# A change to a kernel

A Trainium2 kernel in raw Bass. Each change is traced through the code before it is run; then its result is given, and at the end why.

## The inputs

From the reference program:

~~~python
D_MODEL = 1024
BATCH = 1
SEQ = 512
DEPTH = 2
PLE_DIM = 256
MLA_HEADS = 8
MLA_NOPE = 64
MLA_ROPE = 32
MLA_V = 64
MLA_QK = MLA_NOPE + MLA_ROPE
MLA_Q_LORA = 384
MLA_KV_LORA = 128
ROPE_THETA = 10000.0
Q_BLOCK = 128
FNET_GROUPS = 4
GQA_Q_HEADS = 8
GQA_KV_HEADS = 2
GQA_GROUP = GQA_Q_HEADS // GQA_KV_HEADS
GQA_HEAD_DIM = 64
WINDOW = 128
WIN_BLOCK = 128
FFN_DIM = -(-8 * D_MODEL // (3 * 256)) * 256
RMS_EPS = 1e-6
IN_SPLITS = (MLA_Q_LORA, MLA_KV_LORA, MLA_ROPE,
             GQA_Q_HEADS * GQA_HEAD_DIM, GQA_KV_HEADS * GQA_HEAD_DIM, GQA_KV_HEADS * GQA_HEAD_DIM,
             D_MODEL, D_MODEL, D_MODEL)
IN_COLS = sum(IN_SPLITS)
HEAD_DIM = 64
A_HEADS = 8
B_HEADS = 4
DILATED_CONFIGS = ((128, 1), (512, 4), (2048, 16))
MAX_WINDOW = 2048
A_WIDTH = A_HEADS * HEAD_DIM
B_QK_WIDTH = B_HEADS * 2 * HEAD_DIM
B_V_WIDTH = B_HEADS * 2 * HEAD_DIM
ATTN_IN = 3 * A_WIDTH + 2 * B_QK_WIDTH + B_V_WIDTH
ATTN_OUT = A_WIDTH + B_V_WIDTH
LRU_WIDTH = D_MODEL
def setup_inputs(seed=0):
    out = dict(first_inputs(seed))
    for name, value in second_inputs(seed + 1).items():
        if name != "x":
            out[name + "_2"] = value
    return out
def setup_inputs(seed=0):
    import zlib
    import numpy as np
    out = dict(_drawn_inputs(seed))
    spreads = {}
    factors = {'mla_q_norm': 4.023,
     'gqa_sink': 5.316,
     'attn_norm_2': 6.695,
     'a_q_norm_2': 8.0,
     'a_k_norm_2': 8.0,
     'b_q_norm_2': 8.0,
     'b_k_norm_2': 8.0,
     'b_sub_norm_2': 8.0,
     'b_lam_q1_2': 7.848,
     'b_lam_k1_2': 8.0,
     'rec_norm_2': 8.0,
     'rec_conv_b_2': 5.307,
     'rec_gate_a_b_2': 58.297,
     'rec_gate_x_b_2': 56.971,
     'ffn_norm_2': 5.825,
     'ffn_conv_b_2': 8.0}
    for name, (base, spread) in spreads.items():
        noise = np.random.default_rng([zlib.crc32(name.encode()), seed]).standard_normal(out[name].shape)
        drawn = base * np.exp(spread * noise) if base else spread * noise
        out[name] = __import__('jax').numpy.asarray(drawn.astype(out[name].dtype))
    for name, factor in factors.items():
        out[name] = (out[name] * factor).astype(out[name].dtype)
    return out
~~~

## The kernel

This version passes the check below. Parts that the changes do not touch are left out, as marked.

~~~python
from contextlib import ExitStack
import numpy as np
import concourse.bass as bass
from concourse import mybir
P = 128
SEQ = 512
ST = SEQ // P
DM = 1024
DT = DM // P
LAYERS = 2
FFN1 = 2816
FT1 = FFN1 // P
FFN2 = 3 * DM
FT2 = FFN2 // P
MLA_H, MLA_QK, MLA_NOPE, MLA_ROPE, MLA_V = 8, 96, 64, 32, 64
# ... lines 16 to 19 left out
DIL_H, DIFF_H = 8, 4
# ... lines 21 to 27 left out
FGROUP = 256
# ... lines 29 to 60 left out
SLOTS = 4
SPLIT_BY_DVE = (11, 12, 14, 15)
BLOCKS = 8
AHEAD = 3
BANKS = 4
SUM_AT, SPREAD_AT = 3, 6
# ... lines 67 to 72 stand in the diff
ALU = mybir.AluOpType
ACT = mybir.ActivationFunctionType
AXX = mybir.AxisListType.X
def column_plan():
    at, n = {}, 0
# ... lines 78 to 87 left out
    for name, tiles in names:
        at[name] = n
# ... lines 90 to 95 stand in the diff
        for k in range(0, rows, DM):
            u.append((name, l, k, min(DM, rows - k), c, P))
    def gates_and_branch(name, l, rows, gate, tiles=range(DT)):
# ... lines 99 to 101 left out
    for l in range(LAYERS):
# ... lines 103 to 119 left out
        for n in range(DT):
            product("w_ffn_down", l, FFN1, n * P)
        u.append(("w_ple_proj", l, 0, PLE, 0, 4 * P))
# ... lines 123 to 133 stand in the diff
                u.append(("attn_w_in_2 by heads", 0, k, 2 * P, QK_CHUNKS.index(c), SEQ))
            else:
                u.append(("attn_w_in_2", 0, k, 2 * P, (2 if c == CHUNK_VA else 5) * SEQ, SEQ))
# ... lines 137 to 147 left out
    conv_ffn(1)
    return u
UNITS = unit_list()
# ... lines 151 to 156 stand in the diff
                 gain=None, n=0, stat=False, y=None, gy=None, t=0, made=None, kt=0, first=False, last=False, op=0, mode=None,
                 heads=0, comps=1, out=None, l=0, proj=None, rope=None, qk=None, att=None, res=None, norm=None, taps=0, ahead=None, put_off=False, last_square=None):
        self.kind, self.reps, self.units, self.tiles, self.per = kind, reps, units, tiles, per
        self.u0, self.t0, self.base = u0, t0, base
        self.rb, self.width, self.where = rb, width, where
        self.src, self.dst, self.gain, self.n, self.stat = src, dst, gain, n, stat
        self.y, self.gy, self.t, self.made, self.kt = y, gy, t, made, kt
        self.first, self.last, self.op, self.mode, self.heads, self.comps = first, last, op, mode, heads, comps
        self.out, self.l, self.proj, self.rope, self.qk, self.att = out, l, proj, rope, qk, att
        self.norm, self.taps, self.ahead, self.put_off = norm, taps, ahead, put_off
        self.late, self.res, self.late_copy = False, res, None
        self.tables, self.halves, self.begun, self.cq, self.op_hi = None, False, False, None, 0
        self.rows, self.second, self.last_square = None, None, last_square
    def at(self, signal, k, r=0):
        return self.base.get(signal, 0) + r * self.per.get(signal, 0) + k
    def unit(self, j, r=0):
        return self.u0 + r * self.units + j
    def bank(self, k):
        if self.kind in HOSTS:
            k %= BANKS - 1
        return (self.t0 + k) % BANKS
    def use(self, k, r=0):
        if self.kind in HOSTS:
            n = BANKS - 1
            return (self.t0 + k % n) // BANKS + k // n
        return (self.t0 + k) // BANKS + r * (self.tiles // BANKS)
# ... lines 183 to 187 left out
def plan():
    steps, count = [], {}
    at = [0, 0]
    def add(kind, reps=1, units=0, tiles=0, per=(), **opt):
        st = Stage(kind, reps, units, tiles, dict(per), u0=at[0], t0=at[1], base=dict(count), **opt)
        at[0] += reps * units
        at[1] += reps * tiles
        for k, v in st.per.items():
            count[k] = count.get(k, 0) + reps * v
        steps.append(st)
        return st
    def norm(rb, width, where="now", ahead=None, last=None):
        per = {k: 1 for k in ("norm_summed", "mean_square_ready", "factors_ready")}
# ... lines 201 to 210 left out
    def operand(src, dst, gain, n, stat, y=None, gy=None, t=0, made=None, ahead=None):
        per = {"operand_hi_ready": n, "operand_ready": n}
# ... lines 213 to 222 left out
    def branch(kt, src, first, last, op=None, norms=(), reps=4, t=0):
        op, per = need(kt) if op is None else op, {"gate_ready": 2} | ({} if first else {"product_ready": 2})
# ... lines 225 to 227 left out
    def out_y(src, kt, y, op=None):
# ... lines 229 to 231 left out
    def residual(src, kt, gain):
        n, op = -(-kt // BLOCKS), need(kt)
        per = {}
        if gain:
            add("zero", per={"sum_cleared": 1})
            per = {"operand_hi_ready": 4, "operand_ready": 4, "square_ready": 4, "square_added": 4}
        return add("residual", 2, 4 * n, 4, per, kt=kt, src=src, gain=gain, op=op)
    def attention(mode, groups, out, **opt):
        pairs, host = groups * ST, opt["made"]
        n = 2 * pairs
        per = {k: n for k in ("scores_ready", "exp_ready", "probs_turned", "turned_copied", "probs_ready")}
# ... lines 243 to 248 left out
        per = {k: 2 * (diff + dil) for k in ("scores_ready", "exp_ready", "scores_read")}
# ... lines 250 to 258 left out
    for l in range(LAYERS):
# ... lines 260 to 281 left out
        heads = add("mla_heads", units=5, tiles=16, per={"part_multiplied": 4 + 7, "rope_scaled": 1}, op=need_cq, made=cq)
        bm = add("branch_mla", units=2 * (DT - 2), tiles=16, per={"gate_ready": DT - 2, "product_ready": DT - 2}, kt=GQA_H // 2, src="OC", op=need_oc, t=2)
        attention("mla", MLA_H // 2, "OA", l=l, rope=rp, made=bm)
        bm.att.qk, heads.att = heads, bm.att
# ... lines 286 to 288 left out
        rows = add("ple_in", per={"operand_hi_ready": 2, "operand_ready": 2}, made=load)
        need_rows = need(2)
        out_y("MG", DT, "YH", op).rows = rows
        second = add("ple_first", units=1, tiles=4, per={"ple_projected": 3}, op=need_rows, t=4, put_off=True)
        second.norm = norm("Y", DM, "woven")
# ... lines 294 to 296 left out
        if l == LAYERS - 1:
            tables2 = add("tables2_load", per={"tables_loaded": 32})
# ... lines 299 to 303 left out
        first = add("ple_first", units=1, tiles=4, per={"ple_projected": 3}, op=need_rows, put_off=True)
        first.norm = norm("Y", DM, "woven")
# ... lines 306 to 308 left out
        ple = add("ple", units=DT, tiles=DT, per={"product_ready": DT, "square_ready": DT, "square_added": DT - 1, "gate_half_ready": 1, "product_half_ready": 1, "square_half_ready": 1}, op=need(DT), made=first, put_off=True)
        ple.op_hi, ple.second = op_hi, second
# ... lines 311 to 318 left out
    v.res.halves = True
    def conv_ffn(l, gain):
# ... lines 321 to 329 stand in the diff
    add("zero_u", per={"zeros_set": 1}, taps=4)
    add("recurrent", units=2 + 2 * DT, tiles=4 * DT,
        per={"conv_begun": DT, "conv_tap_added": 3 * DT, "part_multiplied": 14, "gate_ready": DT, "decay_ready": DT, "tanh_ready": DT, "decay_squared": DT, "decay_rest_ready": DT, "root_ready": DT,
             "gated_input_ready": DT, "scan_input_ready": DT, "scan_done": DT, "product_ready": DT, "operand_hi_ready": 2 * DT, "operand_ready": 2 * DT},
# ... lines 334 to 340 stand in the diff
def build(nc, wall, wnyq, xin, pin, posi, posc, cols, consts, gmask, dft, dftc, dil, lamv, out_):
    with ExitStack() as ctx:
# ... lines 343 to 351 left out
        def sem(name):
            return ctx.enter_context(nc.semaphore(name))
        MX, NM = place("MX", [P, 8]), place("NM", [P, 8])
        X = place("X", [P, DT, SEQ])
        h_at = base[0]
        HH, HL = place("HH", [P, DT, SEQ], F32R), place("HL", [P, DT, SEQ], F32R)
        YH = place("YH", [P, DT, SEQ], at=h_at + 16 * KB)
        w_at = base[0]
        WRAW = place("WRAW", [P, SLOTS, BLOCKS * P])
        WLO = place("WLO", [P, SLOTS, BLOCKS * P], F32R, at=w_at)
        WHI = place("WHI", [P, SLOTS, BLOCKS * P], F32R)
        SG = place("SG", [P, 4, SEQ])
        SQ, TM = place("SQ", [P, 2, SEQ]), place("TM", [P, 2, SEQ])
# ... lines 365 to 390 left out
        def work(name, shape, at, dt=F32):
            return place(name, shape, dt, at=s_at + int(at * KB))
# ... lines 393 to 403 left out
        PT, PTG, BT = work("PT", [P, 4, SEQ], 28), work("PTG", [P, 4, SEQ], 40), work("BT", [P, 2, ST, 3 * P], 28)
# ... lines 405 to 414 left out
        F1H, F1L = work("F1H", [P, FT1, SEQ], 0, F32R), work("F1L", [P, FT1, SEQ], 44, F32R)
# ... lines 416 to 419 left out
        HQ, SGY = work("HQ", [P, 16, SEQ], 64), work("SGY", [P, 2, SEQ], 96)
        BT2, UB1 = place("BT2", [P, 4, SEQ], at=o_at + 6 * KB), place("UB1", [P, SEQ], at=o_at + 14 * KB)
# ... lines 422 to 435 stand in the diff
        turn_ps, stat_ps = ps[6:8], ps[7]
        conv_ps = ps[4:8]
        update_ps = ps[4:7]
# ... lines 439 to 444 stand in the diff
        const_in = sem("const_in")
        ld, pos_in, turn_in = sem("ld"), sem("pos_in"), sem("turn_in")
        cst = sem("cst")
        S = {}
# ... lines 449 to 452 left out
        for st in STEPS:
            for name in st.per:
                sig(name)
        def repeat(e, st, body, peel=0):
            for r in range(min(peel, st.reps)):
                body(r)
            left = st.reps - peel
            if left == 1:
                body(st.reps - 1)
            elif left > 1:
                with e.Fori(peel, st.reps) as r:
                    body(r)
        def tile_of(t, A):
            return A[:, t, :] if isinstance(t, int) else A[:, bass.ds(t, 1), :].rearrange("p o s -> p (o s)")
        def col(name, t=0):
            c = COL[name] + t
            return COLS[:, c:c + 1] if isinstance(c, int) else COLS[:, bass.ds(c, 1)]
# ... lines 470 to 495 left out
        def probs_at(st, q, c=None):
# ... lines 497 to 585 left out
        def output_ahead_of(st):
            return next(s for s in reversed(STEPS[:STEPS.index(st)]) if s.kind == "out_y")
        def fifth_low_by_dve(st):
# ... lines 589 to 594 stand in the diff
            return x.rearrange("p (n e) -> p e n", e=2)
# ... lines 596 to 622 left out
        def _(pe):
            def weights(u):
                if isinstance(u, int) and u == 0:
                    pe.wait_ge(first_lo, 1)
                else:
                    pe.wait_ge(wt_lo, u)
            def three(out_, w_at, x_hi, x_lo, first, last):
                pe.matmul(out_, WHI[w_at], x_hi, start=first, stop=False)
                pe.matmul(out_, WHI[w_at], x_lo, start=False, stop=False)
                return pe.matmul(out_, WLO[w_at], x_hi, start=False, stop=last)
# ... lines 633 to 1042 left out
            def opening_fast(st):
# ... lines 1044 to 1054 left out
                            mm.then_inc(unit_used, 1)
                for j in range(2, 4):
# ... lines 1057 to 1068 stand in the diff
                for m in range(CHUNK_STEPS, STEPS_QKV):
                    j, s = divmod(m, ST)
# ... lines 1071 to 1203 left out
            def ple_first(st):
# ... lines 1205 to 1212 left out
            def ple(st):
# ... lines 1214 to 1216 left out
            def recurrent(st):
# ... lines 1218 to 1233 left out
                gates(11, 18, 4)
# ... lines 1235 to 1241 stand in the diff
                    norm(st)
                elif st.kind in does:
                    does[st.kind](st)
        @block.scalar
        def _(act):
            def split_early(n):
                s = n % SLOTS
                act.wait_ge(raw[s], 16 * (n // SLOTS + 1))
                act.activation(WHI[:, s, :], WRAW[:, s, :], ACT.Copy).then_inc(wt_hi, 1)
            def split_of(st, j, r=0):
                n = st.unit(j) + AHEAD
# ... lines 1253 to 1258 stand in the diff
                    act.activation(WHI[:, s, :], WF[:, f % FOLDED, :], ACT.Copy).then_inc(wt_hi, 1)
                    return
# ... lines 1261 to 1266 stand in the diff
                act.activation(SQ[:, i % 2 if slot is None else slot, :], src, ACT.Square)\
                   .then_inc(S[done] if isinstance(done, str) else done, 1)
            def init(st):
                act.dma_start(CONST[:, :], consts).then_inc(const_in, 16)
                act.dma_start(COLS[:, 0:DT], cols[:, 0:DT]).then_inc(gain_in, 16)
# ... lines 1272 to 1523 left out
            def residual(st):
                n = st.units // 4
                def body(r):
                    for j in range(st.units):
                        k = j // n
                        if j % n == n - 1 and st.gain:
                            act.wait_ge(bank_free[st.bank(k)], st.use(k, r) + 1)
                            act.wait_ge(S["square_added"], st.at("square_added", k - 1, r))
                            t = r * 4 + k
                            act.activation(tile_of(t, HH), tile_of(t, X), ACT.Copy, scale=col(st.gain, t)).then_inc(S["operand_hi_ready"], 1)
                            act.activation(SQ[:, k % 2, :], tile_of(t, X), ACT.Square).then_inc(S["square_ready"], 1)
                        else:
                            act.wait_ge(unit_used, st.unit(j, r))
                        split_of(st, j, r)
                        if j % n == n - 1 and STEPS[-1].made is st:
                            act.wait_ge(bank_free[st.bank(k)], st.use(k, r) + 1)
                            act.dma_start(out_[r * 4 + k], X[:, r * 4 + k, :]).then_inc(S["output_stored"], 16)
                repeat(act, st, body, 0 if st.u0 + st.reps * st.units + AHEAD < NU and not st.halves else st.reps)
# ... lines 1542 to 1552 left out
                            act.activation(tile_of(r * 2 + j // 2, F1H), TM[:, j // 2, :], ACT.Copy).then_inc(S["operand_hi_ready"], 1)
# ... lines 1554 to 1642 left out
                        act.activation(O2H[:, out_tile(g), :], out_bank(att, g)[:, :], ACT.Copy).then_inc(S["operand_hi_ready"], 1)
# ... lines 1644 to 1664 left out
            def out_hi(st, h):
                act.wait_ge(S["out_scaled"], st.at("out_scaled", h + 1))
                act.activation(O2H[:, out_tile(h), :], UB[h % 2][:, :], ACT.Copy).then_inc(S["operand_hi_ready"], 1)
            def conv_tail(st, k, r, w, bias, taps):
                act.wait_ge(bank_free[st.bank(k)], st.use(k, r) + 1)
                act.activation(conv_ps[k][:, :], U[:, k, taps - 1:taps - 1 + SEQ], ACT.Identity, scale=w, bias=bias).then_inc(S["conv_begun"], 1)
            def conv_ffn(st):
                def body(r):
                    for j in range(4):
                        t = r * 2 + j // 2 + (FT2 if j % 2 else 0)
                        conv_tail(st, j, r, col(f"ffn_conv_w_2{st.l}_2", t), col(f"ffn_conv_b_2{st.l}", t), 3)
                        split_of(st, j, r)
                        if j % 2 == 0:
                            act.wait_ge(S["conv_tap_added"], st.at("conv_tap_added", 2 * j + 2, r))
# ... lines 1679 to 1686 stand in the diff
                    act.wait_ge(bank_free[st.bank(k)], st.use(k) + 1)
                    act.activation(conv_ps[t % 4][:, :], U[:, t % 4, 3:3 + SEQ], ACT.Identity, scale=col("rec_conv_w_20_3", t),
                                   bias=col("rec_conv_b_20", t)).then_inc(S["conv_begun"], 1)
                def conv_hi(t):
                    act.wait_ge(S["conv_tap_added"], st.at("conv_tap_added", 3 * t + 3))
# ... lines 1692 to 1772 left out
            def finish(st):
# ... lines 1774 to 1780 stand in the diff
                    does[st.kind](st)
        @block.vector
        def _(dve):
# ... lines 1784 to 1791 left out
            def angles(st):
                n = 0
                def step(ins):
                    nonlocal n
                    ins.then_inc(S["table_stepped"], 1)
                    n += 1
                    dve.wait_ge(S["table_stepped"], st.at("table_stepped", n))
# ... lines 1799 to 1844 left out
                            dve.scalar_tensor_tensor(lo[:, t, :], x, col(st.gain, i - 1), h, ALU.mult, ALU.subtract).then_inc(S["operand_ready"], 1)
                        else:
                            dve.tensor_tensor(lo[:, t, :], x, h, ALU.subtract).then_inc(S["operand_ready"], 1)
# ... lines 1848 to 1876 left out
            def add_square(st, k, r, slot):
                dve.wait_ge(S["square_added"], st.at("square_added", k, r))
                dve.wait_ge(S["sum_cleared"], st.at("sum_cleared", 1 if first_of(st) else 0))
                dve.tensor_tensor(ACC[:, :], ACC[:, :], SQ[:, slot, :], ALU.add).then_inc(S["square_added"], 1)
            def remainder(st, dst, src, k, r, gain=None):
                hi, lo = dst
                dve.wait_ge(S["operand_hi_ready"], st.at("operand_hi_ready", k, r))
                if gain is None:
                    dve.tensor_tensor(lo, src, hi.bitcast(F32), ALU.subtract).then_inc(S["operand_ready"], 1)
                else:
                    dve.scalar_tensor_tensor(lo, src, gain, hi.bitcast(F32), ALU.mult, ALU.subtract).then_inc(S["operand_ready"], 1)
# ... lines 1888 to 1908 left out
                    dve.scalar_tensor_tensor(PG[:, 0, s - 2, groups, :], late, RC["X"][:, s:s + 1], early_, ALU.mult, ALU.add)\
                       .then_inc(S["tokens_folded"], 1)
                    dve.scalar_tensor_tensor(early_, late, RC["X"][:, s:s + 1], early_, ALU.mult, ALU.subtract).then_inc(bank_free[st.bank(k)], 1)
# ... lines 1912 to 1940 left out
                        dve.scalar_tensor_tensor(MG[:, n - 1, :], GT[:, :], 1.0, MG[:, n - 1, :], ALU.add, ALU.mult).then_inc(S["product_ready"], 1)
# ... lines 1942 to 1994 left out
                        dve.scalar_tensor_tensor(MG[:, t, :], TM[:, 0, :], 0.5, MG[:, t, :], ALU.mult, ALU.add).then_inc(S["product_ready"], 1)
# ... lines 1996 to 2026 left out
                        dve.tensor_tensor(tile_of(t, MG), tile_of(t, MG), TM[:, j // 2, :], ALU.add).then_inc(S["product_ready"], 1)
# ... lines 2028 to 2162 left out
            def residual(st):
                n = st.units // 4
                def body(r):
                    for k in range(4):
                        t = r * 4 + k
                        dve.wait_ge(unit_used, st.unit(n * k + n - 1, r) + 1)
                        dve.tensor_tensor(tile_of(t, X), tile_of(t, X), ps[st.bank(k)][:, :], ALU.add).then_inc(bank_free[st.bank(k)], 1)
                        if st.gain:
                            remainder(st, (tile_of(t, HH), tile_of(t, HL)), tile_of(t, X), k + 1, r, col(st.gain, t))
                            dve.wait_ge(S["square_ready"], st.at("square_ready", k + 1, r))
                            add_square(st, k, r, k % 2)
                repeat(dve, st, body)
# ... lines 2175 to 2186 left out
                        dve.tensor_tensor(TM[:, k, :], TM[:, k, :], SG[:, k, :], ALU.mult).then_inc(S["product_ready"], 1)
# ... lines 2188 to 2192 left out
                    dve.tensor_tensor(POL[:, t, :], PT_IN[:, t, :], POH[:, t, :].bitcast(F32), ALU.subtract).then_inc(S["operand_ready"], 1)
# ... lines 2194 to 2208 left out
                        dve.tensor_tensor(YP[:, n, late], ple_at(n)[:, late], SG[:, n % 4, late], ALU.mult).then_inc(S["product_ready"], 1)
                        return
                    dve.tensor_tensor(YP[:, n, :], ple_at(n), SG[:, n % 4, :], ALU.mult).then_inc(S["product_ready"], 1)
# ... lines 2212 to 2229 left out
                def step(ins):
                    nonlocal n
                    ins.then_inc(S["decay_stepped"], 1)
                    n += 1
                    dve.wait_ge(S["decay_stepped"], st.at("decay_stepped", n))
# ... lines 2235 to 2338 left out
            def conv(st, k, r, dst, w, taps):
# ... lines 2340 to 2342 left out
                for m in range(n):
                    d = dst if m == n - 1 else src
                    dve.scalar_tensor_tensor(d, U[:, k, n - 1 - m:n - 1 - m + SEQ], w(n - 1 - m), src, ALU.mult, ALU.add)\
                       .then_inc(S["conv_tap_added"], 1)
                    if m < n - 1:
                        dve.wait_ge(S["conv_tap_added"], st.at("conv_tap_added", n * k + m + 1, r))
            def conv_ffn(st):
                dve.wait_ge(S["factor_rows_ready"], st.at("factor_rows_ready", 0))
                dve.wait_ge(S["zeros_set"], st.at("zeros_set", 0))
                def body(r):
# ... lines 2353 to 2358 stand in the diff
                        if j % 2:
# ... lines 2360 to 2367 stand in the diff
                    dve.wait_ge(unit_used, st.unit(j) + 1)
                    scaled(st, k, 0, U[:, t % 4, 3:3 + SEQ])
                def conv_of(t):
                    dve.wait_ge(S["conv_begun"], st.at("conv_begun", t + 1))
# ... lines 2372 to 2398 left out
                def product(n):
                    dve.wait_ge(S["scan_done"], st.at("scan_done", n + 1))
                    dve.wait_ge(S["gate_ready"], st.at("gate_ready", n + 1))
                    dve.tensor_tensor(gate_at(n), gate_at(n), RT[:, n, :], ALU.mult).then_inc(S["product_ready"], 1)
# ... lines 2403 to 2456 left out
                out_lo(DT - 1)
# ... lines 2458 to 2464 stand in the diff
        @block.gpsimd
        def _(pool):
            def remainder_of(st, j, r=0):
                n = st.unit(j) + AHEAD
# ... lines 2469 to 2480 stand in the diff
                pool.memset(WNRAW[:, :], 0.0).then_inc(S["nyquist_cleared"], 1)
                pool.memset(NY[:, :].bitcast(F32), 0.0).then_inc(S["nyquist_cleared"], 1)
            def remainder_early(n):
                pool.wait_ge(wt_hi, n + 1)
                pool.tensor_tensor(WLO[:, n % SLOTS, :], WRAW[:, n % SLOTS, :], WHI[:, n % SLOTS, :].bitcast(F32), ALU.subtract)\
                    .then_inc(wt_lo, 1)
            def units(st):
                def body(r):
                    for j in range(st.units):
# ... lines 2490 to 2495 left out
                        if st.kind == "recurrent" and j - 1 in SPLIT_BY_DVE:
                            pool.wait_ge(wt_lo, st.unit(j) + AHEAD - 1)
                        if j == 0 and st.kind == "branch" and isinstance(r, int) and r == 0:
                            pool.wait_ge(wt_lo, st.unit(j) + AHEAD - 1)
# ... lines 2500 to 2506 stand in the diff
                    pool.memset(ACC[:, :], 0.0).then_inc(S["sum_cleared"], 1)
                    pool.wait_ge(S["sum_cleared"], st.at("sum_cleared", 1))
# ... lines 2509 to 2513 left out
                        pool.tensor_tensor(ACC[:, :], ACC[:, :], SQ[:, i % 2, :], ALU.add).then_inc(S["square_added"], 1)
# ... lines 2515 to 2530 left out
            def bias_of(st, n):
# ... lines 2532 to 2535 left out
                slot = bias_at(DIFF_H + n // 2, n % 2)
# ... lines 2537 to 2613 left out
def packed_weights(inputs):
# ... lines 2615 to 2621 stand in the diff
            a = a[:, c0:c0 + cols].reshape(FGROUPS, FGROUP, cols)
            both = np.concatenate([a[:, :P], a[:, (FGROUP - np.arange(P)) % FGROUP]])
# ... lines 2624 to 2638 left out
def packed_columns(inputs):
    cols = np.zeros((P, N_COLS), np.float32)
# ... lines 2641 to 2670 left out
    scale = np.where(half % 2 == 0, 1.0, -1.0) / np.sqrt(SEQ * FGROUP)
# ... lines 2672 to 2696 left out
    build(nc, out_=y, **aps)
    got = run_bass_kernel_spmd(nc, [arrays], core_ids=[0])
    return np.ascontiguousarray(got.results[0]["y"].reshape(DM, SEQ).T).reshape(1, SEQ, DM)
~~~

## The check

Each version is built for the chip and then run in the instruction-level simulator with its race detector on. The run must end, and the outputs must be finite and agree with the reference within bounds. A version can fail by a data race, a semaphore race, a deadlock, NaN or inf, wrong values, a read of memory that it has not written, or a refusal by the build. The simulator fills memory that was never written with NaN and refuses most reads of bytes that still belong to an earlier tile. The race detector takes semaphore waits and drains, with what follows from them, as order. Queue order serves between TensorE's matmuls and transposes, except in the row-tile case below; on another engine it does not order a compute instruction's write after an earlier compute instruction's read, whatever the distance. It also counts as data races, when nothing orders them, two engines on one PSUM bank and 32-partition quadrant, reads included; two matmuls from different row tiles of one tiling mode into one bank and quadrant; and two Pool instructions in which different Q7 cores both read or both write the same 16 partitions, the cores being counted from each operand's start partition. A wait on an engine's compute instruction covers its earlier compute instructions. Most reads of SBUF or PSUM bytes last written under another tensor's name are refused, padding included.

## Change 1, to the kernel above

~~~diff
--- before.py
+++ after.py
@@ -67,6 +67,15 @@
 WARM = 7
 UNREAD = 0
 LINE = 128
+CHUNKS = ((0, 4), (4, 4), (8, 4))
+HALF = SEQ // 2
+EXTRA = 4
+PAIR_STEPS = 7
+A21, A11, A12, A22 = range(4)
+S1, S2, S4 = range(3)
+B11, B12, B21, B22, T1, T3, T2, T4 = range(8)
+PRODUCTS = ((0, "slot", A11, B11), (2, "slot", A12, B21), (4, "slot", A22, T4), (6, "slot", A21, T3),
+            (5, "extra", S1, T1), (1, "extra", S2, T2), (3, "extra", S4, B22))
 F32 = mybir.dt.float32
 F32R = mybir.dt.float32r
 I32 = mybir.dt.int32
@@ -90,6 +99,9 @@
         n += tiles
     return at, n
 COL, N_COLS = column_plan()
+def pair_order(pairs, blocks):
+    first = [(p, b) for b in range(blocks) for p in range(2)]
+    return first + [(p, b) for p in range(2, pairs) for b in range(blocks)]
 def unit_list():
     u = []
     def product(name, l, rows, c):
@@ -123,11 +135,16 @@
         for n in range(DT):
             product("w_ple_gate", l, DM, n * P)
     def conv_ffn(l):
-        for n in range(FT2):
-            product("ffn_w_up_2", l, DM, n * P)
-            product("ffn_w_up_2", l, DM, FFN2 + n * P)
-        for n in range(DT):
-            product("ffn_w_down_2", l, FFN2, n * P)
+        for k0, m in CHUNKS:
+            last = 2 * (k0 + m) == FT2
+            for n in range(2 * k0, 2 * (k0 + m)):
+                product("ffn_w_up_2", l, DM, n * P)
+                product("ffn_w_up_2", l, DM, FFN2 + n * P)
+            for p, b in pair_order(DT // 2 - last, m // 2):
+                u.append(("ffn_w_down_2 paired", l, k0 + 2 * b, 2, 2 * p * P, 2 * P))
+            if last:
+                for n in range(DT - 2, DT):
+                    u.append(("ffn_w_down_2", l, 2 * k0 * P, 2 * m * P, n * P, P))
     for c in range(6):
         for k in range(0, DM, 2 * P):
             if c in QK_CHUNKS:
@@ -151,6 +168,7 @@
 NU = len(UNITS)
 FOLD_UNITS = [n for n, unit in enumerate(UNITS) if unit[0] == "w_branch_b mirrored"]
 FOLDS = {n: f for f, n in enumerate(FOLD_UNITS)}
+PAIRED = {n: q for q, n in enumerate(n for n, unit in enumerate(UNITS) if unit[0].endswith(" paired"))}
 HOSTS = ("fourier_branch", "branch_mla")
 class Stage:
     def __init__(self, kind, reps, units, tiles, per, *, u0, t0, base, rb=None, width=0, where=None, src=None, dst=None,
@@ -321,9 +339,18 @@
         op = need(DT)
         n = norm("X", DM, "inner", ahead=3)
         add("zero_u", per={"zeros_set": 1}, taps=3)
-        add("conv_ffn", FT2 // 2, 4, 4, {"conv_begun": 4, "conv_tap_added": 8, "gate_ready": 2, "product_ready": 2, "operand_hi_ready": 2, "operand_ready": 2}, l=l, op=op, norm=n)
-        if gain:
-            residual("F2", FT2, gain)
+        for k0, m in CHUNKS:
+            last = 2 * (k0 + m) == FT2
+            up = add("conv_ffn", m, 4, 4, {"conv_begun": 4, "conv_tap_added": 8, "gate_ready": 2, "product_ready": 2, "operand_hi_ready": 3, "operand_ready": 3, "mixed": 3},
+                     l=l, op=op, norm=n if k0 == 0 else None)
+            pairs = DT // 2 - last
+            per = {"first_copied": pairs, "pair_step": PAIR_STEPS * pairs}
+            if last:
+                per |= {"tail_added": 2}
+            if last and gain:
+                add("zero", per={"sum_cleared": 1})
+                per |= {"operand_hi_ready": DT, "operand_ready": DT, "square_ready": DT, "square_added": DT}
+            add("down", 1, pairs * m // 2 + 2 * last, 8, per, made=up, heads=pairs, last=last, gain=gain)
     conv_ffn(0, "rec_norm_20")
     op = need(DT)
     n = norm("X", DM, "inner", ahead=3)
@@ -334,7 +361,6 @@
         op=op, norm=n)
     residual("RO", DT, "ffn_norm_21").late = True
     conv_ffn(1, None)
-    residual("F2", FT2, None)
     add("finish", per={"output_stored": 16 * DT}, made=steps[-1])
     return steps
 STEPS = plan()
@@ -422,14 +448,15 @@
         UB = (RBX, UB1)
         VQ, FQ = work("VQ", [P, P], 100), work("FQ", [P, P], 100.5)
         O2H, O2L = work("O2H", [P, DT, SEQ], 64, F32R), work("O2L", [P, DT, SEQ], 80, F32R)
-        F2H, F2L = work("F2H", [P, FT2, SEQ], 0, F32R), work("F2L", [P, FT2, SEQ], 48, F32R)
+        FTH, FTL = work("FTH", [P, 16, SEQ], 0, F32R), work("FTL", [P, 16, SEQ], 32, F32R)
+        XRAW, XLO, XHI = work("XRAW", [P, EXTRA, 3 * 2 * P], 64), work("XLO", [P, EXTRA, 3 * 2 * P], 64, F32R), work("XHI", [P, EXTRA, 3 * 2 * P], 76, F32R)
         GG, XR = work("GG", [P, DT, SEQ], 0), work("XR", [P, DT, SEQ], 16)
         XRH, XRL = work("XRH", [P, DT, SEQ], 32, F32R), work("XRL", [P, DT, SEQ], 48, F32R)
         RT, IT = work("RT", [P, DT, SEQ], 64), work("IT", [P, DT, SEQ], 80)
         DECAY = work("DECAY", [P, DT, SEQ], 32)
         ROH, ROL = work("ROH", [P, DT, SEQ], 16, F32R), work("ROL", [P, DT, SEQ], 48, F32R)
         pair = {"H": (HH, HL), "OB": (OBH, OBL), "OC": (OCH, OCL), "OA": (OAH, OAL), "MG": (MGH, MGL), "CQ": (CQH, CQL),
-                "F1": (F1H, F1L), "O2": (O2H, O2L), "F2": (F2H, F2L), "RO": (ROH, ROL)}
+                "F1": (F1H, F1L), "O2": (O2H, O2L), "RO": (ROH, ROL)}
         source = {"X": X, "CQ": CQ, "YH": YH, "YP": YP}
         RB = {"X": RBX, "Q": RBQ, "K": RBK}
         ps = [ctx.enter_context(nc.psum_tensor(f"ps{b}", [P, SEQ], F32)) for b in range(8)]
@@ -439,6 +466,7 @@
         raw = [sem(f"raw{s}") for s in range(SLOTS)]
         wt_hi, wt_lo, first_lo = sem("wt_hi"), sem("wt_lo"), sem("first_lo")
         unit_used = sem("unit_used")
+        weights_summed, slot_hi = sem("weights_summed"), sem("slot_hi")
         bank_free = [sem(f"bank_free{b}") for b in range(BANKS)]
         x_in = [sem(f"x_in{h}") for h in range(len(X_PIECES))]
         gain_in = sem("gain_in")
@@ -589,6 +617,23 @@
             return st.ahead is not None and st.where == "inner" and st.ahead >= SLOTS + 1
         def first_of(st):
             return st.made is not None and st.made.kind == "init"
+        def halves(x):
+            return x.rearrange("p a s -> p (a s)").rearrange("p (n c) -> p n c", c=HALF)
+        def mixed_rows(r):
+            return FTH[:, 4 * r + 2:4 * r + 4, :], FTL[:, 4 * r + 2:4 * r + 4, :]
+        def blocks_of(st):
+            return -(-st.made.reps // 2)
+        def order_of(st):
+            return pair_order(st.heads, blocks_of(st))
+        def ended_at(st, j):
+            if not 0 <= j < st.heads * blocks_of(st):
+                return None
+            p, b = order_of(st)[j]
+            return p if b == blocks_of(st) - 1 else None
+        def pair_bank(p, b):
+            return 4 * (p % 2) + b
+        def sum_of(e, i):
+            return XRAW[:, e, i * 2 * P:(i + 1) * 2 * P]
         def gate_at(n):
             return GG[:, n, :] if n < 2 else conv_ps[n % 4][:, :]
         def by_frequency(x):
@@ -1057,12 +1102,50 @@
                     tile(st, j, j, 0, pair["H"], DT)
             def loop_h(st):
                 def body(r):
-                    if isinstance(r, int) and r == 0:
+                    if isinstance(r, int) and r == 0 and st.norm is not None:
                         (opening_fast if st.kind == "conv_ffn" else opening_slow)(st)
                         return
                     for j in range(4):
                         tile(st, j, j, r, pair["H"], DT)
-                repeat(pe, st, body, 1)
+                repeat(pe, st, body, st.reps if st.kind == "conv_ffn" else 1)
+            def down(st):
+                up, blocks = st.made, blocks_of(st)
+                if st.at("pair_step", 0) > 0:
+                    pe.wait_ge(S["pair_step"], st.at("pair_step", 0))
+                for j, (p, b) in enumerate(order_of(st)):
+                    if b == 0 and p == 0:
+                        for k in range(4):
+                            pe.wait_ge(bank_free[st.bank(k)], st.use(k))
+                    if b == 0 and p >= 2:
+                        pe.wait_ge(S["pair_step"], st.at("pair_step", PAIR_STEPS * (p - 1)))
+                    weights(st.unit(j))
+                    s, e = st.unit(j) % SLOTS, PAIRED[st.unit(j)] % EXTRA
+                    for i in range(2):
+                        k = 2 * b + i
+                        if p == 0:
+                            pe.wait_ge(S["operand_ready"], up.at("operand_ready", 3, k))
+                        for h, home, block_, x in PRODUCTS:
+                            at = slice((2 * block_ + i) * P, (2 * block_ + i + 1) * P)
+                            w_hi, w_lo = (WHI[:, s, at], WLO[:, s, at]) if home == "slot" else (XHI[:, e, at], XLO[:, e, at])
+                            row, cols_ = 4 * k + x // 2, slice(x % 2 * HALF, (x % 2 + 1) * HALF)
+                            o = ps[pair_bank(p, h // 2)][:, h % 2 * HALF:(h % 2 + 1) * HALF]
+                            first = k == 0 and h in (0, 2, 4, 6)
+                            last = k == 2 * blocks - 1
+                            pe.matmul(o, w_hi, FTH[:, row, cols_], start=first, stop=False, skip_group_check=True)
+                            pe.matmul(o, w_hi, FTL[:, row, cols_], start=False, stop=False, skip_group_check=True)
+                            mm = pe.matmul(o, w_lo, FTH[:, row, cols_], start=False, stop=last, skip_group_check=True)
+                    mm.then_inc(unit_used, 1)
+                if st.last:
+                    down_tail(st, len(order_of(st)))
+            def down_tail(st, j0):
+                pe.wait_ge(S["pair_step"], st.at("pair_step", 2 * PAIR_STEPS))
+                for n in range(2):
+                    weights(st.unit(j0 + n))
+                    s, kt = st.unit(j0 + n) % SLOTS, 2 * st.made.reps
+                    for i in range(kt):
+                        row = 4 * (i // 2) + i % 2
+                        mm = three(ps[4 + n][:, :], (slice(None), s, slice(i * P, i * P + P)), FTH[:, row, :], FTL[:, row, :], i == 0, i == kt - 1)
+                    mm.then_inc(unit_used, 1)
             def qkv(st):
                 att = st.att
                 opening_rows(st)
@@ -1235,7 +1318,7 @@
                 for j in range(12, 18):
                     tile(st, j, j + 14, 0, pair["H"], DT)
             does = dict(init=init, fourier=fourier, fourier_branch=fourier_branch, branch=branch, branch_mla=branch_mla, proj=proj, mla_heads=mla_heads, rope=rope,
-                        out_y=out_y, residual=out_y, swiglu=loop_h, conv_ffn=loop_h, qkv=qkv, ple_first=ple_first, ple=ple,
+                        out_y=out_y, residual=out_y, swiglu=loop_h, conv_ffn=loop_h, down=down, qkv=qkv, ple_first=ple_first, ple=ple,
                         recurrent=recurrent)
             for st in STEPS:
                 if st.kind == "norm" and st.where == "now":
@@ -1253,6 +1336,9 @@
                 s = n % SLOTS
                 if isinstance(r, int) and (n + r * st.units >= NU or n + r * st.units in EARLY):
                     return
+                if isinstance(r, int) and n + r * st.units in PAIRED:
+                    split_paired(n + r * st.units)
+                    return
                 if isinstance(r, int) and n + r * st.units in FOLDS:
                     f = FOLDS[n + r * st.units]
                     act.wait_ge(S["weights_folded"], 2 * f + 2)
@@ -1261,6 +1347,13 @@
                 act.wait_ge(raw[s], 16 * (n // SLOTS + 1) + r * (16 * (st.units // SLOTS)) if st.units % SLOTS == 0
                             else 16 * (n // SLOTS + 1))
                 act.activation(WHI[:, s, :], WRAW[:, s, :], ACT.Copy).then_inc(wt_hi, 1)
+            def split_paired(n):
+                s, q = n % SLOTS, PAIRED[n]
+                act.wait_ge(raw[s], 16 * (n // SLOTS + 1))
+                act.wait_ge(weights_summed, 4 * q + 2)
+                act.activation(WHI[:, s, :], WRAW[:, s, :], ACT.Copy).then_inc(slot_hi, 1)
+                act.wait_ge(weights_summed, 4 * q + 4)
+                act.activation(XHI[:, q % EXTRA, :], XRAW[:, q % EXTRA, :], ACT.Copy).then_inc(wt_hi, 1)
             def square(st, src, i, r=0, done="square_ready", slot=None):
                 if st.at("square_added", i - 1) > 0:
                     act.wait_ge(S["square_added"], st.at("square_added", i - 1, r))
@@ -1679,8 +1772,37 @@
                             act.activation(SG[:, j, :], conv_ps[j][:, :], ACT.Gelu_apprx_tanh).then_inc(S["gate_ready"], 1)
                         else:
                             act.wait_ge(S["product_ready"], st.at("product_ready", 1 + j // 2, r))
-                            act.activation(tile_of(r * 2 + j // 2, F2H), SG[:, j, :], ACT.Copy).then_inc(S["operand_hi_ready"], 1)
-                repeat(act, st, body, 1)
+                            act.activation(FTH[:, 4 * r + j // 2, :], SG[:, j, :], ACT.Copy).then_inc(S["operand_hi_ready"], 1)
+                    act.wait_ge(S["mixed"], st.at("mixed", 3, r))
+                    act.activation(mixed_rows(r)[0], TM[:, :, :], ACT.Copy).then_inc(S["operand_hi_ready"], 1)
+                repeat(act, st, body, st.reps)
+            def down(st):
+                for j in range(st.units):
+                    split_of(st, j)
+                    if st.last and ended_at(st, j - 1) is not None:
+                        for t in range(2):
+                            finished(st, 2 * ended_at(st, j - 1) + t)
+                    if st.last and j == st.units - 1:
+                        finished(st, DT - 2)
+                    p = ended_at(st, j)
+                    if p is not None:
+                        act.wait_ge(unit_used, st.unit(j) + 1)
+                        if p:
+                            act.wait_ge(S["pair_step"], st.at("pair_step", PAIR_STEPS * p))
+                        act.activation(TM[:, 0, 0:HALF], ps[pair_bank(p, 0)][:, 0:HALF], ACT.Copy).then_inc(S["first_copied"], 1)
+                if st.last:
+                    finished(st, DT - 1)
+            def finished(st, t):
+                if t < DT - 2:
+                    act.wait_ge(S["pair_step"], st.at("pair_step", PAIR_STEPS * (t // 2 + 1)))
+                else:
+                    act.wait_ge(S["tail_added"], st.at("tail_added", t - DT + 3))
+                if st.gain:
+                    act.activation(HH[:, t, :], X[:, t, :], ACT.Copy, scale=col(st.gain, t)).then_inc(S["operand_hi_ready"], 1)
+                    act.wait_ge(S["square_added"], st.at("square_added", t - 1))
+                    act.activation(SQ[:, t % 2, :], X[:, t, :], ACT.Square).then_inc(S["square_ready"], 1)
+                if STEPS[-1].made is st:
+                    act.dma_start(out_[t], X[:, t, :]).then_inc(S["output_stored"], 16)
             def recurrent(st):
                 def conv_begun(t):
                     k = t if t < 4 else 9 + t
@@ -1774,7 +1896,7 @@
                 act.wait_ge(S["output_stored"], st.at("output_stored", 16 * DT))
             does = dict(init=init, operand=operand, norm=norm, fourier=fourier, fourier_branch=fourier_branch, branch=branch, branch_mla=branch_mla, proj=proj, mla_heads=mla_heads,
                         rope=rope, out_y=out_y, residual=residual, swiglu=swiglu, ple_load=ple_load, ple_first=ple_first,
-                        ple=ple, tables2_load=tables2_load, tables2=tables2, qkv=qkv, conv_ffn=conv_ffn,
+                        ple=ple, tables2_load=tables2_load, tables2=tables2, qkv=qkv, conv_ffn=conv_ffn, down=down,
                         recurrent=recurrent, finish=finish)
             for st in STEPS:
                 if st.kind in does:
@@ -2353,6 +2475,7 @@
                     for j in range(4):
                         t = r * 2 + j // 2
                         c = t + (FT2 if j % 2 else 0)
+                        sums_of(st, j, r)
                         dve.wait_ge(unit_used, st.unit(j, r) + 1)
                         scaled(st, j, r, U[:, j, 2:2 + SEQ])
                         conv(st, j, r, conv_ps[j][:, :], lambda m: col(f"ffn_conv_w_2{st.l}_{m}", c), 3)
@@ -2360,8 +2483,86 @@
                             dve.wait_ge(S["conv_tap_added"], st.at("conv_tap_added", 2 * j + 2, r))
                             dve.wait_ge(S["gate_ready"], st.at("gate_ready", 1 + j // 2, r))
                             dve.tensor_tensor(SG[:, j, :], conv_ps[j][:, :], SG[:, j - 1, :], ALU.mult).then_inc(S["product_ready"], 1)
-                            remainder(st, (tile_of(t, F2H), tile_of(t, F2L)), SG[:, j, :], 1 + j // 2, r)
-                repeat(dve, st, body)
+                            if j == 3:
+                                mixed(st, r, halves(SG), (2, 3, 6, 7))
+                            remainder(st, (FTH[:, 4 * r + j // 2, :], FTL[:, 4 * r + j // 2, :]), SG[:, j, :], 1 + j // 2, r)
+                    remainder(st, mixed_rows(r), TM[:, :, :], 3, r)
+                repeat(dve, st, body, st.reps)
+            def sums_of(st, j, r=0):
+                n = st.unit(j, r) + AHEAD
+                if n not in PAIRED:
+                    return
+                s, q = n % SLOTS, PAIRED[n]
+                e, at = q % EXTRA, [WRAW[:, s, i * 2 * P:(i + 1) * 2 * P] for i in range(4)]
+                dve.wait_ge(raw[s], 16 * (n // SLOTS + 1))
+                dve.tensor_tensor(sum_of(e, S1), at[A21], at[A22], ALU.add).then_inc(weights_summed, 1)
+                dve.tensor_tensor(at[A21], at[A21], at[A11], ALU.subtract).then_inc(weights_summed, 1)
+                dve.wait_ge(weights_summed, 4 * q + 2)
+                dve.tensor_tensor(sum_of(e, S2), at[A22], at[A21], ALU.add).then_inc(weights_summed, 1)
+                dve.wait_ge(weights_summed, 4 * q + 3)
+                dve.tensor_tensor(sum_of(e, S4), at[A12], sum_of(e, S2), ALU.subtract).then_inc(weights_summed, 1)
+            def mixed(st, r, b, at):
+                b11, b12, b21, b22 = at
+                t = halves(TM)
+                dve.wait_ge(S["product_ready"], st.at("product_ready", 2, r))
+                dve.tensor_tensor(t[:, 0:2, :], b[:, b12:b12 + 1, :].to_broadcast([P, 2, HALF]), b[:, b11:b22 + 1:b22 - b11, :], ALU.subtract)\
+                   .then_inc(S["mixed"], 1)
+                dve.wait_ge(S["mixed"], st.at("mixed", 1, r))
+                dve.tensor_tensor(t[:, 2, :], b[:, b11, :], t[:, 1, :], ALU.subtract).then_inc(S["mixed"], 1)
+                dve.wait_ge(S["mixed"], st.at("mixed", 2, r))
+                dve.tensor_tensor(t[:, 3, :], b[:, b21, :], t[:, 2, :], ALU.subtract).then_inc(S["mixed"], 1)
+            def pair_added(st, p):
+                n = 0
+                def step(ins):
+                    nonlocal n
+                    ins.then_inc(S["pair_step"], 1)
+                    n += 1
+                def wait(k):
+                    dve.wait_ge(S["pair_step"], st.at("pair_step", PAIR_STEPS * p + k))
+                t, y1, y2 = halves(TM), X[:, 2 * p, :], X[:, 2 * p + 1, :]
+                bank = [ps[pair_bank(p, b)] for b in range(4)]
+                dve.wait_ge(S["first_copied"], st.at("first_copied", p + 1))
+                step(dve.tensor_tensor(t[:, 3, :], t[:, 0, :], bank[0][:, HALF:SEQ], ALU.add))
+                step(dve.tensor_tensor(y1, y1, bank[1][:, :], ALU.add))
+                wait(1)
+                step(dve.tensor_tensor(t[:, 1, :], t[:, 3, :], bank[2][:, HALF:SEQ], ALU.add))
+                step(dve.tensor_tensor(t[:, 2, :], t[:, 3, :], bank[3][:, 0:HALF], ALU.add))
+                step(dve.tensor_tensor(y2, y2, bank[2][:, :], ALU.add))
+                wait(3)
+                step(dve.tensor_tensor(y1, y1, TM[:, 0, :], ALU.add))
+                wait(5)
+                both = y2.rearrange("p (n c) -> p n c", c=HALF)
+                step(dve.tensor_tensor(both, both, t[:, 2:3, :].to_broadcast([P, 2, HALF]), ALU.add))
+                if p == 2:
+                    dve.wait_ge(S["pair_step"], st.at("pair_step", PAIR_STEPS * p + PAIR_STEPS))
+                    for b in range(4):
+                        dve.engine_nop().then_inc(bank_free[st.bank(b)], 2)
+            def down(st):
+                for j in range(st.units):
+                    p = ended_at(st, j - 1)
+                    if p is not None:
+                        pair_added(st, p)
+                    sums_of(st, j)
+                    if st.last and j == st.units - 1:
+                        tail_added(st, DT - 2, j - 1)
+                    p = ended_at(st, j - 2)
+                    if st.last and p is not None:
+                        for t in range(2):
+                            finished(st, 2 * p + t)
+                if st.last:
+                    finished(st, DT - 2)
+                    tail_added(st, DT - 1, st.units - 1)
+                    finished(st, DT - 1)
+                else:
+                    pair_added(st, st.heads - 1)
+            def tail_added(st, t, j):
+                dve.wait_ge(unit_used, st.unit(j) + 1)
+                dve.tensor_tensor(X[:, t, :], X[:, t, :], ps[t - 2][:, :], ALU.add).then_inc(S["tail_added"], 1)
+            def finished(st, t):
+                if st.gain:
+                    remainder(st, (HH[:, t, :], HL[:, t, :]), X[:, t, :], t + 1, 0, col(st.gain, t))
+                    dve.wait_ge(S["square_ready"], st.at("square_ready", t + 1))
+                    add_square(st, t, 0, t % 2)
             def recurrent(st):
                 def channel(t):
                     j, k = (t, t) if t < 4 else (t + 2, t + 9)
@@ -2458,7 +2659,7 @@
             does = dict(init=init, operand=operand, norm=norm, zero=zero, fourier=fourier, fourier_branch=fourier_branch, branch=branch, branch_mla=branch_mla, proj=proj,
                         mla_heads=mla_heads, rope=rope, out_y=out_y, residual=residual, swiglu=swiglu,
                         ple=ple, tables2=tables2, qkv=qkv, zero_u=zero_u,
-                        conv_ffn=conv_ffn, recurrent=recurrent)
+                        conv_ffn=conv_ffn, down=down, recurrent=recurrent)
             for st in STEPS:
                 if st.kind in does:
                     does[st.kind](st)
@@ -2469,12 +2670,23 @@
                 if isinstance(r, int) and (n + r * st.units >= NU or n + r * st.units in EARLY):
                     return
                 s = n % SLOTS
+                if isinstance(r, int) and n + r * st.units in PAIRED:
+                    remainder_paired(n + r * st.units)
+                    return
                 pool.wait_ge(wt_hi, n + 1 + r * st.units)
                 if isinstance(r, int) and n + r * st.units in FOLDS:
                     whole = WF[:, FOLDS[n + r * st.units] % FOLDED, :]
                 else:
                     whole = WRAW[:, s, :]
                 pool.tensor_tensor(WLO[:, s, :], whole, WHI[:, s, :].bitcast(F32), ALU.subtract).then_inc(wt_lo, 1)
+            def remainder_paired(n):
+                s, q = n % SLOTS, PAIRED[n]
+                e = q % EXTRA
+                pool.wait_ge(weights_summed, 4 * q + 4)
+                pool.wait_ge(slot_hi, q + 1)
+                pool.tensor_tensor(WLO[:, s, :], WRAW[:, s, :], WHI[:, s, :].bitcast(F32), ALU.subtract)
+                pool.wait_ge(wt_hi, n + 1)
+                pool.tensor_tensor(XLO[:, e, :], XRAW[:, e, :], XHI[:, e, :].bitcast(F32), ALU.subtract).then_inc(wt_lo, 1)
             def init(st):
                 pool.wait_ge(cst, 3)
             def fourier(st):
@@ -2500,7 +2712,7 @@
                         if not (st.put_off and r == st.reps - 1 and j == st.units - 1):
                             remainder_of(st, j, r)
                 last = st.u0 + st.reps * st.units + AHEAD >= NU
-                repeat(pool, st, body, st.reps if last or st.put_off else 1)
+                repeat(pool, st, body, st.reps if last or st.put_off or st.kind in ("conv_ffn", "down") else 1)
             def operand(st):
                 src, (hi, lo) = source[st.src], pair[st.dst]
                 if st.stat and not first_of(st):
@@ -2615,7 +2827,11 @@
     w = np.zeros((NU, P, BLOCKS * P), np.float32)
     for n, (name, layer, r0, rows, c0, cols) in enumerate(UNITS):
         a = inputs[name.split()[0]][layer]
-        if rows == 0:
+        if name.endswith(" paired"):
+            a = a[2 * r0 * P:2 * (r0 + rows) * P, c0:c0 + cols].reshape(rows, 2, P, 2, P)
+            for b, (f, c) in enumerate(((0, 1), (0, 0), (1, 0), (1, 1))):
+                w[n, :, b * rows * P:(b + 1) * rows * P] = a[:, f, :, c].transpose(1, 0, 2).reshape(P, rows * P)
+        elif rows == 0:
             both = np.concatenate([a[r0:r0 + 4], inputs[name.split()[1]][layer][r0:r0 + 4]])
             w[n] = both.transpose(1, 0, 2).reshape(P, BLOCKS * P)
         elif name == "w_branch_b mirrored":
~~~

### Trace

1. The diff, hunk by hunk:
- Constants: `CHUNKS`, 7 Winograd products, `PRODUCTS`, `EXTRA = 4`.
- `unit_list`: the down weights become paired units per chunk, plus two plain units in the last chunk; `PAIRED` numbers them.
- `plan`: `conv_ffn` with 4 reps, then `down` (8 tiles), three times; `residual("F2")` goes.
- Buffers: FTH 0..32 KB, FTL 32..64, XRAW and XLO both at 64, XHI at 76..88, in place of F2H/F2L.
- Semaphores: `weights_summed`, `slot_hi`, `mixed`, `first_copied`, `pair_step`, `tail_added`.
- PE: `down` and `down_tail`, on all eight banks.
- ACT: `split_paired`, mixed copies, `down`.
- DVE: `sums_of`, `mixed`, `pair_added`, `down`.
- Pool: `remainder_paired`. Host: packing of paired units.

2. Algebra. Packing `((0, 1), (0, 0), (1, 0), (1, 1))` is (f, c), so the slots hold A21, A11, A12, A22. `sums_of` gives S1 = A21+A22, A21 := A21-A11, S2 = A22+A21-A11, S4 = A12-S2. `mixed` with (2, 3, 6, 7) takes slice 2:8:5, that is, halves 2 and 7. It gives T1 = B12-B11, T3 = B12-B22, T2 = B11-T3, T4 = B21-T2. The banks hold [P1|P6], [P2|P3], [P4|P5], [P7|-]. `pair_added` gives y1 = [P1+P2 | P1+P6+P5+P3] and y2 = [U3+P4 | U3+P5], with U3 = P1+P6+P7. With the flipped signs of T3 and T4 these are the Winograd outputs. Values agree.

3. Accumulation flags. `first = k == 0 and h in (0, 2, 4, 6)`: each bank gets one start, on its first half. By the Trainium skill's PSUM page this clears the bits of the whole bank, so h = 5, 1, 3, issued later without start, overwrite at k = 0 and add afterwards. No second start falls in a bank before it is consumed. Closed.

4. Space. XRAW is 4*768*4 = 12288 bytes, so 64..76 KB; XHI ends at 88. The removed F2L reached 96. FTL ends at 64. No growth.

5. Reuse of an extra slot. Does S1 for q overwrite XLO of q-4 while PE reads it? The DVE waits for `raw[s]` of unit n, whose load into the ring slot needs unit n-4 used; paired unit q-4 is no later than n-4. The loader's own lines are left out, but the ring of four requires this. Pool writes WLO after `weights_summed` 4q+4 and `slot_hi` q+1, so both readers of WRAW are done; it writes XLO after `wt_hi` n+1. The final Pool increment covers the earlier Pool instruction.

6. Inside `sums_of`, the second instruction overwrites `at[A21]`, which the first reads, with no wait between them: `...sum_of(e, S1), at[A21], at[A22]...` then `...at[A21], at[A21], at[A11]...`. The stated rule gives no order to this write after a read on DVE. The kernel's `early_` pair, a read followed by an in-place update, has the same shape and is accepted, so the detector may treat an in-place update leniently. This remains possible, not certain.

7. Progress. `order_of` with 4 pairs is (0,0),(1,0),(0,1),(1,1),(2,0),(2,1),(3,0),(3,1); pairs end at j = 2, 3, 5, 7. ACT at j = 2 first splits unit 5, whose sums DVE issued at its j = 2, then waits for unit 2 and copies. DVE at j = 3 runs `pair_added(0)`. PE at j = 4 waits for `pair_step` +7, at j = 6 for +14. No wait points forward in a circle. Three conv units ahead (reps 3, j = 1, 2, 3) prepare down units 0, 1, 2, so every paired unit has a `sums_of`.

8. `bank_free`: 8 tiles mean 2 per bank, and the `engine_nop` adds 2 at p = 2, present in every chunk. Banks 0-3 of pair 2 are then consumed. Pair 3 on banks 4-7 is read by DVE before the next chunk's `scaled`, and ACT's `conv_tail` waits for that. Closed for the exit from `down`.

9. The entry into `down` is the other side. `pair_bank(1, b)` is 4..7, and `conv_ps = ps[4:8]`. Is rep 3 of `conv_ffn` finished with banks 4-7 when PE starts j = 1? In the first `down`, PE's waits up to there are:
- `bank_free[st.bank(k)], st.use(k)` for the four banks;
- `operand_ready`, `up.at("operand_ready", 3, k)` for k = 0, 1 at j = 0, that is, reps 0 and 1;
- `weights(st.unit(0))` and `weights(st.unit(1))`.
At j = 1, p is 1, so no operand wait is made. Reps 2 and 3 are awaited only at j = 2.

10. What does each wait prove? The body of `scaled` is left out, but ACT's `conv_tail` waits for `bank_free ... + 1` before it reads U and writes `conv_ps[k]`, so that increment precedes the convolution. For bank 3, rep 3 it proves DVE has issued and finished `scaled(3)` and its earlier work, including the taps on bank 6. It proves nothing of `conv_begun` for j = 3, the two taps on bank 7, or `dve.tensor_tensor(SG[:, j, :], conv_ps[j][:, :], ...)` at j = 3.
Weights of down unit 1 come from ACT's `split_of` at rep 3, j = 2. In the body that stands after `conv_tail(2)` and before `ACT.Gelu_apprx_tanh` on `conv_ps[2]`, and before `conv_tail(3)`. DVE's sums for that unit stand at the top of its j = 2. So neither chain reaches the end of rep 3.

11. Concrete case: PE j = 1 issues h = 4 into bank 6 and h = 6 into bank 7. Against them stand ACT's Gelu read of bank 6, ACT's write of bank 7, and DVE's taps and product on bank 7. No printed semaphore orders them. PE's 42 matmuls at j = 0 usually leave time, but time is not order. The skill's PSUM page calls two engines on one bank and quadrant a collision. Pool's few hidden lines in `units` could add a wait, though nothing printed suggests one for `conv_ffn`.

12. TM: ACT's first copy into `TM[:, 0, 0:HALF]` follows unit 2, for which PE waited on `operand_ready` of rep 3, so `mixed` and both readers are done. Later pairs wait for 7p steps. The tail uses banks 4 and 5 after 14 steps. Both close.

13. Weighing: the algebra, counts and slots hold. The first fault met is pair 1, block 0 writing banks 6 and 7 with rep 3 of the first chunk unfinished, unordered on every schedule. The unwaited overwrite of A21 remains a possible data race, not a certain one. The forecast is a data race on PSUM.

Verdict before the run: it fails with a data race (chance of passing: 23 in 100).

### Result

The version failed with a data race.

~~~text
PsumBankConflict: PSUM bank conflict (core 0): PE WRITE(ps6) and the earlier Activation READ(ps6) both use PSUM bank 6, partitions 0-31, and nothing orders them: the earlier instruction is Activation instruction #1391 and engine PE is only synchronized with Activation instructions through #1390.
Prior Instruction I-17419 : ACT Activation wait:S[conv_tap_added]>=30 out=[dt.float32@SG_58_set+1024:[[2048, 128], [1, 512]]] in=[dt.float32@ps6_set:[[512, 128], [1, 512]], 0, 1, 0] func=ActivationFunctionType.Gelu_apprx_tanh  update:S[gate_ready]++1
Current Instruction I-9844 :  PE Matmult out=[dt.float32@ps6_set:[[512, 128], [1, 256]]] in=[dt.float32r@FTH_163_set+1792:[[8192, 128], [1, 256]], dt.float32r@WHI_57_set+1792:[[4096, 128], [1, 128]]] start_tensor_calc=True stop_tensor_calc=False tile_size=(128, 128) tile_position=(0, 0) 
~~~

## Trying a fix

Step 11 found it: I-9844, writing `ps6` at columns 0 to 255, is pair 1's product `h = 4`; I-17419 is rep 3's `Gelu_apprx_tanh` on `conv_ps[2]`. PE's order covers #1390, one short of #1391. Step 6's unwaited overwrite gets its wait too.

~~~diff
--- before.py
+++ after.py
@@ -1117,4 +1117,6 @@
                         for k in range(4):
                             pe.wait_ge(bank_free[st.bank(k)], st.use(k))
+                    if b == 0 and p == 1:
+                        pe.wait_ge(S["product_ready"], up.at("product_ready", 2, up.reps - 1))
                     if b == 0 and p >= 2:
                         pe.wait_ge(S["pair_step"], st.at("pair_step", PAIR_STEPS * (p - 1)))
@@ -2497,4 +2499,5 @@
                 dve.wait_ge(raw[s], 16 * (n // SLOTS + 1))
                 dve.tensor_tensor(sum_of(e, S1), at[A21], at[A22], ALU.add).then_inc(weights_summed, 1)
+                dve.wait_ge(weights_summed, 4 * q + 1)
                 dve.tensor_tensor(at[A21], at[A21], at[A11], ALU.subtract).then_inc(weights_summed, 1)
                 dve.wait_ge(weights_summed, 4 * q + 2)
~~~

The second product of rep 3 follows both Gelu reads, `conv_begun` and all taps, so waiting for it frees banks 4 to 7 before pair 1. It needs only conv units that PE has already issued, so no circle arises. The `4 * q + 1` wait counts DVE's own increment. No space or count changes. The remaining risk is a later fault in the pair sums, the tail or left-out lines, which this early stop hid. Chance of passing: 77 in 100.

The patched version gave wrong values.

~~~text
output 0 (1, 512, 1024): relative error 1.235e+00 (under 2e-2 is asked for); farthest at (0, 474, 558): 169.71168518066406 for -142.11985778808594
~~~

### A second try, on top of the first

The first fault is gone: the run now ends, and wrong values that the early stop hid show up. The single relative error names no instruction, so the cause comes from recounting. `conv_ffn` used to be one stage of `FT2 // 2` reps, so `t = r * 2 + j // 2` numbered all 24 tiles. The change's `for k0, m in CHUNKS` makes three stages of 4 reps, and `r` restarts at 0 in each. The units move on with `st.u0`, but `col(...)` still selects convolution weights and biases of tiles 0 to 7 and 24 to 31 for chunks 1 and 2, which need 8 to 23 and 32 to 47. ACT and DVE both need `2 * k0` added. The rows of `FTH` rightly stay relative to the chunk.

~~~diff
--- before.py
+++ after.py
@@ -344,4 +344,5 @@
             up = add("conv_ffn", m, 4, 4, {"conv_begun": 4, "conv_tap_added": 8, "gate_ready": 2, "product_ready": 2, "operand_hi_ready": 3, "operand_ready": 3, "mixed": 3},
                      l=l, op=op, norm=n if k0 == 0 else None)
+            up.first_tile = 2 * k0
             pairs = DT // 2 - last
             per = {"first_copied": pairs, "pair_step": PAIR_STEPS * pairs}
@@ -1767,5 +1768,5 @@
                 def body(r):
                     for j in range(4):
-                        t = r * 2 + j // 2 + (FT2 if j % 2 else 0)
+                        t = st.first_tile + r * 2 + j // 2 + (FT2 if j % 2 else 0)
                         conv_tail(st, j, r, col(f"ffn_conv_w_2{st.l}_2", t), col(f"ffn_conv_b_2{st.l}", t), 3)
                         split_of(st, j, r)
@@ -2477,5 +2478,5 @@
                     for j in range(4):
                         t = r * 2 + j // 2
-                        c = t + (FT2 if j % 2 else 0)
+                        c = st.first_tile + t + (FT2 if j % 2 else 0)
                         sums_of(st, j, r)
                         dve.wait_ge(unit_used, st.unit(j, r) + 1)
~~~

With the offset, chunk 2 ends at tile 23 and column 47, the last of the `2 * FT2`, and both engines use the same tile for bias and taps. Only operand addresses within `COLS` change, so no wait, count or space total moves. The seven products, the packing and the pair sums agree on recounting. What remains is a second value fault in left-out lines, such as `scaled`, or lost accuracy in the mixed products. Chance of passing: 90 in 100.

The patched version passed the check.

The run confirms both repairs together; the patched version was not run on a chip. The `product_ready` wait cures the bank race, and the chunk offset cures the values. The `product_ready` wait gives up pair 1's first products starting while rep 3 of `conv_ffn` is unfinished. The `4 * q + 1` wait was tested by no run alone, and in the first run PE had passed the weights of two paired units without it.

## Why change 1 failed

The check's rule decides it: two engines on one PSUM bank and quadrant need an order. Before the change, `residual` used `ps[st.bank(k)]`, banks 0 to 3, guarded by `bank_free`; the new pairs also take `conv_ps`.
The second rule: an index that restarts in each chunk needs the chunk's offset where its table covers all chunks, as `COLS` does.
A chip has no such order either: the Trainium skill's PSUM page says a real overlap raises `PSUM_COLLISION` and spoils reads.

The trace in hindsight. Steps 9 to 11 decided the race.

Step 13, "the algebra, counts and slots hold", passed over the convolution's columns: `t = r * 2 + j // 2` restarts at 0 in each chunk, while the second and third chunks begin at tiles 8 and 16. Step 2's "Values agree" is true only of the seven products and their sums.

Step 6's doubt about overwriting A21 was not what the first run reported, and the patched version removes it with a wait; the chip is not settled by that. Step 5 rests on the left-out loader, steps 10 and 11 partly on the left-out `scaled` and Pool lines.

To carry over. When a new stage takes over PSUM banks from the previous stage, check for each bank that the writer is ordered after the last use, read or write, in the last repetition, for example by a wait on that use, on a later compute instruction of its engine, or on something that had itself waited for one of these, or by an explicit drain with a wait on what follows from it; waits on weights and early operands need not give that order. When a loop is cut into chunks, check that every index into a table kept for the whole loop carries the chunk's offset; an index into a buffer that each chunk refills, such as the rows of `FTH`, stays relative to the chunk.
